# Hybrid layers of feed-forward, forgetting attention and gated linear attention

A Trainium2 kernel in Tile, and a series of changes to it. Each change is traced through the code, then its result is given.

Each layer runs a feed-forward block, a mixer and a second feed-forward block, with the residual `h` kept in SBUF for all layers. Weights other than the small `w_al` come in through `load_w` into six rotating slots and are split into a high and a low float32r part, and three TensorE matmuls per block (two for the narrow one) form the product in PSUM banks of the tags mm, pp and s. The mixer joins softmax attention with forget gates to gated linear attention, whose decays are handled by levels inside 128-token tiles and by `between` across tiles. VectorE and ScalarE evacuate PSUM, GpSimd does memsets and the power in `inv_rms`, and sync, scalar and GpSimd issue the DMAs. The framework derives all waits from tile accesses; `follows` only adds scheduling order.

## The inputs

The reference program's inputs, by name, type and shape:

~~~text
x: float32 [1, 256, 1024]
meta_tokens: float32 [16, 1024]
w_in: float32 [2, 1024, 5144]
w_alpha_up: float32 [2, 16, 256]
b_alpha: float32 [2, 256]
b_f: float32 [2, 8]
g_gla_out: float32 [2, 512]
w_fox_o: float32 [2, 512, 1024]
w_gla_o: float32 [2, 512, 1024]
w_out: float32 [2, 1024, 1024]
w_ffn1_gu: float32 [2, 1024, 5632]
w_ffn1_down: float32 [2, 2816, 1024]
w_ffn2_gu: float32 [2, 1024, 5632]
w_ffn2_down: float32 [2, 2816, 1024]
g_pre_ffn1: float32 [2, 1024]
g_post_ffn1: float32 [2, 1024]
g_pre_mix: float32 [2, 1024]
g_post_mix: float32 [2, 1024]
g_pre_ffn2: float32 [2, 1024]
g_post_ffn2: float32 [2, 1024]
~~~

## The kernel

This version passes the check below.

~~~python
from contextlib import ExitStack
import numpy as np
import concourse.bass as bass
import concourse.tile as tile
from concourse import mybir
from concourse._compat import with_exitstack
F32 = mybir.dt.float32
F32R = mybir.dt.float32r
I32 = mybir.dt.int32
AF = mybir.ActivationFunctionType
ALU = mybir.AluOpType
AX = mybir.AxisListType
P = 128
META = 16
SEQ = 256
NT = META + SEQ
D = 1024
KC = D // P
FH, FD = 8, 64
GH, GDK, GDV = 4, 64, 128
EPS = 1e-6
NEG = -1e30
LEVELS = (64, 32, 16, 8, 4, 2, 1)
WT, WS = 1024, 512
W_BUFS, S_BUFS = 6, 12
LEAD = 2
WARM = 5, 8
ONE_CHANGE = "functions of one activation table together"
V_PRE1, V_POST1, V_PREM, V_POSTM, V_PRE2, V_POST2 = 0, 8, 16, 24, 32, 40
V_GLA, V_BA, V_BF, NV = 48, 52, 54, 55
C_ID, C_MASK, C_LVL = 0, 128, 400
NC = C_LVL + 128 * (len(LEVELS) + 1)
B_SM, B_GK, B_GQ, B_FK, B_FQ, B_FV, B_GV, B_GR, B_MA, B_MB, NB_IN = 0, 1, 3, 5, 9, 13, 17, 21, 25, 33, 41
TILES = ((0, 16), (16, 128), (144, 128))
@with_exitstack
def hybrid_kernel(ctx: ExitStack, tc: tile.TileContext, xT, w_in, w_al, w_fg, w_o, w_gu1, w_dn1, w_gu2, w_dn2, w_end, g_end, vecs, consts, marks, out):
    nc = tc.nc
    depth = w_in.shape[0]
    NJ = w_gu1.shape[1] // 2
    cp = ctx.enter_context(tc.tile_pool(name="cp", bufs=1))
    wp = ctx.enter_context(tc.tile_pool(name="wp", bufs=4))
    sp = ctx.enter_context(tc.tile_pool(name="sp", bufs=2))
    ps = ctx.enter_context(tc.tile_pool(name="ps", bufs=2, space=bass.MemoryType.PSUM))
    BANKS = {"mm": 2, "pp": 2, "s": 3, "po": 1}
    def bank(tag):
        return ps.tile([P, 512], F32, tag=tag, name=tag, bufs=BANKS[tag])
    vec = cp.tile([P, depth, NV], F32, name="vec")
    nc.sync.dma_start(vec, vecs)
    h = cp.tile([P, KC, NT], F32, name="h")
    con = cp.tile([P, NC], F32, name="con")
    ident = con[:, C_ID : C_ID + P]
    cmask = con[:, C_MASK : C_MASK + NT]
    ones = cp.tile([P, P], F32, name="ones")
    nc.gpsimd.memset(ones, 1.0)
    one = ones[:, 0:1]
    nhalf = cp.tile([P, 4], F32, name="nhalf")
    nc.scalar.activation(nhalf, ones[:, 0:4], AF.Copy, scale=-0.5)
    def follows(later, earlier, why):
        tc.add_manual_dep(later.ins, earlier.ins.name,
                          mybir.DependencyInfo(mybir.DependencyClass.NoSync, mybir.DependencyReason.DATA), reason=why)
    loaded = []
    def fetch(src, n=WT, step=WT):
        w = wp.tile([P, WT], F32, tag="w", name="w", bufs=W_BUFS)
        for a in range(0, n, step):
            nc.sync.dma_start(w[:, a : min(n, a + step)], src[:, a : min(n, a + step)])
        return w
    def load_w(src, n=WT):
        return loaded.pop(0) if loaded else fetch(src, n)
    for i in range(4):
        for c in (2 * i, 2 * i + 1):
            nc.sync.dma_start(h[:, c, :], xT[:, c, :])
        loaded.append(fetch(w_gu1[0, i], step=WT if i else WS))
    nc.sync.dma_start(con, consts)
    held = []
    def split(w, a, b):
        n = b - a
        wh = wp.tile([P, WS], F32R, tag="wh", name="wh", bufs=S_BUFS)
        wl = wp.tile([P, WS], F32R, tag="wl", name="wl", bufs=S_BUFS)
        i = nc.scalar.copy(wh[:, :n], w[:, a:b])
        if held:
            held[1] += 1
            if held[1] >= S_BUFS:
                follows(i, held[0], "the operands of the products under way come first")
                held.clear()
        nc.vector.tensor_tensor(wl[:, :n], w[:, a:b], wh[:, :n].bitcast(F32), ALU.subtract)
        return wh, wl
    def split_all(w, n=WT):
        for a in range(0, n, WS):
            b = min(n, a + WS)
            yield split(w, a, b), b - a
    def mm3(o, w, col, x, start, stop):
        a, b = w[0][:, col : col + P], w[1][:, col : col + P]
        nc.tensor.matmul(o, a, x[0], start=start, stop=False)
        nc.tensor.matmul(o, a, x[1], start=False, stop=False)
        nc.tensor.matmul(o, b, x[0], start=False, stop=stop)
    def mm2(o, w, col, x, start, stop):
        a = w[0][:, col : col + P]
        nc.scalar.copy(a[:, 64:], w[1][:, col + 64 : col + P].bitcast(F32))
        nc.tensor.matmul(o, a, x[0], start=start, stop=False)
        nc.tensor.matmul(o, a, x[1], start=False, stop=stop)
    def run(items, nk, narrow=None):
        def go(w, n):
            at = 0
            parts = split_all(w, n) if not isinstance(w, list) else w
            for s, m in parts:
                for col in range(0, m, P):
                    o, x, k = items[at]
                    (mm2 if o is narrow else mm3)(o, s, col, x, k == 0, k == nk - 1)
                    at += 1
        return go
    def block(src, o, xh, xl, c0):
        w = src if isinstance(src, list) else load_w(src)
        run([(o, (xh[:, c, c0:], xl[:, c, c0:]), c) for c in range(KC)], KC)(w, WT)
    def group(srcs, outs, xh, xl, c0, narrow=None):
        for i, src in enumerate(srcs):
            items = [(o, (xh[:, c, c0:], xl[:, c, c0:]), c) for c in (2 * i, 2 * i + 1) for o in outs]
            run(items, KC, narrow)(load_w(src), WT)
    def idle(after, k):
        o = bank("s")
        for i in range(k):
            m = nc.tensor.matmul(o[:, :P], ident, ident, start=True, stop=True)
            follows(m, after, "only while there is nothing else")
    def inv_rms(parts, n, factor, warm=False):
        m = P if n % P == 0 else n // 4
        tt = range(0, n, m)
        st = bank("po")
        for i, part in enumerate(parts):
            for j, o in enumerate(tt):
                last = nc.tensor.matmul(st[:m, j : j + 1], part[:, o : o + m], one, start=i == 0 and j == 0,
                                        stop=i == len(parts) - 1, skip_group_check=True)
        if warm:
            idle(last, WARM[0])
        ms, rp = sp.tile([P, 4], F32, tag="ms", name="ms"), sp.tile([P, 4], F32, tag="rp", name="rp")
        J = len(tt)
        q = 1.0 / (factor * factor)
        nc.vector.tensor_scalar(ms[:m, :J], st[:m, :J], q / D, q * EPS, ALU.mult, ALU.add)
        nc.gpsimd.tensor_tensor(rp[:m, :J], ms[:m, :J], nhalf[:m, :J], ALU.pow)
        bc = bank("po")
        for j, o in enumerate(tt):
            last = nc.tensor.transpose(bc[:, o : o + m], rp[:m, j : j + 1].broadcast_to([m, P]), ident[:m, :m])
        if warm:
            idle(last, WARM[1])
        return bc[:, :n]
    def prep(l, gcol, c0, yg=None, rb=None):
        n = NT - c0
        xh = cp.tile([P, KC, NT], F32R, tag="xh", name="xh")
        xl = cp.tile([P, KC, NT], F32R, tag="xl", name="xl")
        for c in range(KC):
            hc = h[:, c, c0:]
            if yg is not None:
                t = sp.tile([P, NT], F32, tag="t", name="t")
                m = nc.vector.tensor_tensor(t[:, :n], yg[:, c, :n], rb, ALU.mult)
                if c == 1:
                    follows(m, a, "the first operands first")
                a = nc.vector.tensor_tensor(hc, hc, t[:, :n], ALU.add)
            g = vec[:, l, gcol + c : gcol + c + 1]
            last = nc.scalar.activation(xh[:, c, c0:], hc, AF.Copy, scale=g)
            nc.vector.scalar_tensor_tensor(xl[:, c, c0:], hc, g, xh[:, c, c0:].bitcast(F32), ALU.mult, ALU.subtract)
        if yg is not None:
            held[:] = [last, 0]
        acc = None
        for c in range(KC):
            sq = sp.tile([P, NT], F32, tag="sq", name="sq", bufs=3)
            nc.scalar.activation(sq[:, :n], h[:, c, c0:], AF.Square)
            if acc is not None:
                nc.vector.tensor_tensor(sq[:, :n], acc[:, :n], sq[:, :n], ALU.add)
            acc = sq
        bc = inv_rms([acc], n, 1.0)
        rs = sp.tile([P, NT], F32, tag="rs", name="rs", bufs=1)
        nc.scalar.copy(rs[:, c0:], bc)
        return xh, xl, rs
    class Post:
        def __init__(self, l, gcol, n):
            self.l, self.g, self.n = l, gcol, n
            self.yg = cp.tile([P, KC, NT], F32, tag="yg", name="yg")
            self.acc = None
        def gain(self, m, o):
            nc.vector.tensor_scalar(self.yg[:, m, : self.n], o, vec[:, self.l, self.g + m : self.g + m + 1], None, ALU.mult)
        def add(self, m, o):
            n = self.n
            sq = sp.tile([P, NT], F32, tag="sq", name="sq", bufs=3)
            nc.scalar.activation(sq[:, :n], o, AF.Square)
            if m == KC - 1:
                self.parts, self.last = [self.acc, sq], o
                return
            self.gain(m, o)
            if m:
                nc.vector.tensor_tensor(sq[:, :n], self.acc[:, :n], sq[:, :n], ALU.add)
            self.acc = sq
        def done(self, factor):
            rb = inv_rms(self.parts, self.n, factor, True)
            self.gain(KC - 1, self.last)
            return self.yg, rb
    PAIRS = (("mm", "mm"), ("pp", "pp"), ("s", "s"))
    def finish(fp, hh, hl):
        gb = fp.tile([P, D], F32, tag="gb", name="gb", bufs=1)
        nc.sync.dma_start(gb, g_end.broadcast_to([P, D]))
        yg = cp.tile([P, 2, D], F32, tag="yg", name="yt")
        ss = sp.tile([P, 2, 2], F32, tag="ss", name="ss")
        def gains(f, o2):
            for t, o in enumerate(o2):
                nc.vector.tensor_tensor(yg[:, t, f * WS : (f + 1) * WS], o, gb[:, f * WS : (f + 1) * WS], ALU.mult)
        for f, tag in enumerate(("mm", "pp")):
            o2 = [bank(tag) for t in range(2)]
            k = 0
            while k < NJ:
                for (wh, wl), _ in split_all(load_w(w_end[f, k // 2])):
                    for t, o in enumerate(o2):
                        a, b = (x[:, k, t * P : (t + 1) * P] for x in (hh, hl))
                        nc.tensor.matmul(o, a, wh, start=k == 0, stop=False)
                        nc.tensor.matmul(o, a, wl, start=False, stop=False)
                        nc.tensor.matmul(o, b, wh, start=False, stop=k == NJ - 1)
                    k += 1
            for t, o in enumerate(o2):
                jk = fp.tile([P, WS], F32, tag="jk", name="jk")
                nc.scalar.activation(jk, o, AF.Square, accum_out=ss[:, f, t : t + 1])
            if f == 0:
                gains(f, o2)
        r, rp = sp.tile([P, 2], F32, tag="re", name="re"), sp.tile([P, 2], F32, tag="rpe", name="rpe")
        nc.vector.tensor_tensor(r, ss[:, 0, :], ss[:, 1, :], ALU.add)
        nc.vector.tensor_scalar(r, r, 4.0 / D, 4.0 * EPS, ALU.mult, ALU.add)
        nc.gpsimd.tensor_tensor(rp, r, nhalf[:, :2], ALU.pow)
        gains(1, o2)
        for t in range(2):
            for f in range(2):
                ht = bank("mm" if t and f else "s")
                for i in range(4):
                    nc.tensor.transpose(ht[:, i * P : (i + 1) * P], h[:, 4 * f + i, META + t * P : META + (t + 1) * P], ident)
                y = yg[:, t, f * WS : (f + 1) * WS]
                nc.vector.scalar_tensor_tensor(y, y, rp[:, t : t + 1], ht, ALU.mult, ALU.add)
                (nc.scalar if f else nc.sync).dma_start(out[t, :, f * WS : (f + 1) * WS], y)
    def ffn(l, w_gu, w_dn, xh, xl, rs, gcol, c0):
        n = NT - c0
        with tc.tile_pool(name="ffn", bufs=2) as fp:
            hh = fp.tile([P, NJ, NT], F32R, tag="hh", name="hh", bufs=1)
            hl = fp.tile([P, NJ, NT], F32R, tag="hl", name="hl", bufs=1)
            def act(j, pg, pu):
                tg = fp.tile([P, NT], F32, tag="tg", name="tg")
                nc.vector.tensor_tensor(tg[:, :n], pg, rs[:, c0:], ALU.mult)
                sg = fp.tile([P, NT], F32, tag="sg", name="sg")
                nc.scalar.activation(sg[:, :n], tg[:, :n], AF.Silu)
                tu = fp.tile([P, NT], F32, tag="tu", name="tu")
                nc.vector.tensor_tensor(tu[:, :n], pu, rs[:, c0:], ALU.mult)
                hd = fp.tile([P, NT], F32, tag="hd", name="hd")
                nc.vector.tensor_tensor(hd[:, :n], sg[:, :n], tu[:, :n], ALU.mult)
                nc.scalar.copy(hh[:, j, :n], hd[:, :n])
                nc.vector.tensor_tensor(hl[:, j, :n], hd[:, :n], hh[:, j, :n].bitcast(F32), ALU.subtract)
            o4 = [bank(t)[:, :n] for t in ("mm", "mm", "pp", "pp")]
            group([w_gu[l, i] for i in range(4)], o4, xh, xl, c0)
            act(0, o4[0], o4[2])
            act(1, o4[1], o4[3])
            for j in range(2, NJ):
                o2 = [bank(t)[:, :n] for t in PAIRS[j % 3]]
                for i in range(2):
                    block(w_gu[l, 2 * j + i], o2[i], xh, xl, c0)
                act(j, *o2)
            if l == depth - 1 and w_dn is w_dn2:
                return finish(fp, hh, hl)
            post = Post(l, gcol, n)
            for m in range(KC):
                o = bank("mm" if m % 2 else "pp")[:, :n]
                for k0 in range(0, NJ, 8):
                    k1 = min(NJ, k0 + 8)
                    w = load_w(w_dn[l, m, :, k0 * P : k1 * P], (k1 - k0) * P)
                    run([(o, (hh[:, k, :n], hl[:, k, :n]), k) for k in range(k0, k1)], NJ)(w, (k1 - k0) * P)
                post.add(m, o)
            return post.done(0.5)
    att = cp.tile([P, 2, 4, P], F32, name="att")
    att0 = cp.tile([META, 2, 2, META], F32, name="att0")
    nc.gpsimd.memset(att, 0.0)
    nc.gpsimd.memset(att0, 0.0)
    def slot(hd):
        return 64 * (hd % 2) + 32 * (hd // 2)
    def operands():
        qa = cp.tile([P, FH, NT], F32, tag="qa", name="qa")
        ka = cp.tile([P, FH, NT], F32, tag="ka", name="ka")
        nc.gpsimd.memset(qa[64:96], 0.0)
        nc.gpsimd.memset(ka[64:96], 0.0)
        nc.gpsimd.dma_start(qa[64:72], marks)
        nc.gpsimd.dma_start(ka[96:104], marks)
        return qa, ka
    def mixer(l, xh, xl, rs, qa, ka, c0):
        n = NT - c0
        exps, late = [], []
        def act_exp(o, i, **k):
            exps.append(nc.scalar.activation(o, i, AF.Exp, **k))
        with tc.tile_pool(name="mix", bufs=1) as mp, tc.tile_pool(name="tmp", bufs=2) as tp:
            wal = mp.tile([16, GH * GDK], F32, name="wal")
            nc.sync.dma_start(wal, w_al[l])
            gvm = mp.tile([P, 512], F32, name="gvm")
            fvm = mp.tile([P, 4, P], F32, name="fvm")
            ptms = [mp.tile([P, SEQ], F32, name=f"ptm{i}") for i in range(2)]
            for t in (gvm, fvm, *ptms):
                nc.gpsimd.memset(t, 0.0)
            def scratch(shape, name):
                t = tp.tile([P, 1056], F32, tag="p", name=name)
                k = int(np.prod(shape))
                t = t[:, :k]
                return t.rearrange("p (a b) -> p a b", a=shape[0]) if len(shape) == 2 else t
            first = ["s", "s", "s"]
            ahead = {}
            def block_of(b, c):
                o = bank(first.pop() if first else "mm")[:, : NT - c]
                block(ahead.pop(b), o, xh, xl, c)
                return o
            o4 = [bank(t)[:, :NT] for t in ("mm", "mm", "pp", "pp")]
            group([w_in[l, i] for i in range(4)], o4, xh, xl, 0, o4[0])
            sm = mp.tile([64, NT], F32, name="sm")
            gk = mp.tile([P, 2, NT], F32, name="gk")
            gq = mp.tile([P, 2, NT], F32, name="gq")
            G = mp.tile([P, 2, NT], F32, name="G")
            nc.scalar.copy(sm, o4[0][64:128])
            nc.vector.tensor_tensor(sm, o4[0][0:64], sm, ALU.add)
            nc.vector.tensor_tensor(sm, sm, rs[0:64], ALU.mult)
            nc.vector.tensor_tensor(gk[:, 0, :], o4[1], rs, ALU.mult)
            nc.vector.tensor_tensor(gk[:, 1, :], o4[2], rs, ALU.mult)
            nc.vector.scalar_tensor_tensor(gq[:, 0, :], o4[3], GDK**-0.5, rs, ALU.mult, ALU.mult)
            def decays():
                a, b = scratch((3, NT), "lsa"), scratch((3, NT), "lsb")
                zs = [(sm[32:40], slice(32, 40), 2, V_BF)]
                for f in range(2):
                    z = bank("pp")[:, :NT]
                    nc.tensor.matmul(z, wal[:, f * P : (f + 1) * P], sm[0:16], start=True, stop=True)
                    zs.append((z, slice(0, P), f, V_BA + f))
                for z, rows, f, col in zs:
                    bias = vec[rows, l, col : col + 1]
                    nc.scalar.activation(a[rows, f, :], z, AF.Abs, bias=bias)
                    nc.vector.tensor_scalar(b[rows, f, :], z, bias, 0.0, ALU.add, ALU.min)
                parts = ((slice(32, 40), 2, 3), (slice(0, P), 0, 2))
                for rows, f0, f1 in parts:
                    e = nc.scalar.activation(a[rows, f0:f1, :], a[rows, f0:f1, :], AF.Exp, scale=-1.0)
                for rows, f0, f1 in parts:
                    follows(nc.scalar.activation(a[rows, f0:f1, :], a[rows, f0:f1, :], AF.Ln, bias=1.0), e, ONE_CHANGE)
                for rows, f0, f1 in parts:
                    nc.vector.tensor_tensor(b[rows, f0:f1, :], b[rows, f0:f1, :], a[rows, f0:f1, :], ALU.subtract)
                cf = a[32:40, 2, :]
                nc.vector.tensor_tensor_scan(cf, one[32:40].broadcast_to([8, NT]), b[32:40, 2, :], 0.0, ALU.mult, ALU.add)
                for f in range(2):
                    nc.vector.tensor_tensor_scan(G[:, f, :], one.broadcast_to([P, NT]), b[:, f, :], 0.0, ALU.mult, ALU.add)
                nf = sm[32:40]
                nc.vector.tensor_scalar(nf, cf, -1.0, None, ALU.mult)
                nc.scalar.dma_start(qa[96:104], cf.unsqueeze(1).broadcast_to([8, FH, NT]))
                nc.scalar.dma_start(ka[64:72], nf.unsqueeze(1).broadcast_to([8, FH, NT]))
            def gq1():
                o = block_of(B_GQ + 1, 0)
                nc.vector.scalar_tensor_tensor(gq[:, 1, :], o, GDK**-0.5, rs, ALU.mult, ALU.mult)
            def heads(dst, b, i, scale):
                c = 0 if scale is None else c0
                o = block_of(b, c)
                for j in range(2):
                    s = slice(64 * j, 64 * j + 64)
                    d = dst[0:64, 2 * i + j, c:]
                    if scale is None:
                        nc.vector.tensor_tensor(d, o[s], rs[s, c:], ALU.mult)
                    else:
                        nc.vector.scalar_tensor_tensor(d, o[s], scale, rs[s, c:], ALU.mult, ALU.mult)
            fv = [mp.tile([P, 512], F32, name=f"fv{i}") for i in range(2)]
            vm = mp.tile([P, 2 * META], F32, name="vm")
            nc.gpsimd.memset(vm, 0.0)
            gv = [mp.tile([m, 512], F32, name=f"gv{i}") for i, (_, m) in enumerate(TILES)]
            vts = {}
            def values(b, i):
                o = block_of(b, 0)
                vt = tp.tile([P, NT], F32, tag="vt", name="vt")
                nc.vector.tensor_tensor(vt, o, rs, ALU.mult)
                vts[b] = vt
            def turn_fox(i):
                vt = vts.pop(B_FV + i)
                for j in range(2):
                    s = slice(64 * j, 64 * j + 64)
                    nc.scalar.copy(vm[s, META * j : META * (j + 1)], vt[s, 0:META])
                t = bank("s")
                for k in range(2):
                    nc.tensor.transpose(t[:, k * P : (k + 1) * P], vt[:, 16 + k * P : 16 + (k + 1) * P], ident)
                nc.tensor.transpose(t[: 2 * META, 2 * P : 3 * P], vm, ident)
                for k in range(2):
                    nc.scalar.copy(fv[k][:, i * P : (i + 1) * P], t[:, k * P : (k + 1) * P])
                nc.scalar.copy(fvm[: 2 * META, i, :], t[: 2 * META, 2 * P : 3 * P])
            def turn_gla(i):
                vt = vts.pop(B_GV + i)
                t = bank("s")
                for k, (o, m) in enumerate(TILES):
                    nc.tensor.transpose(t[:m, k * P : (k + 1) * P], vt[:, o : o + m], ident)
                nc.scalar.copy(gvm[slot(i) : slot(i) + META, i * P : (i + 1) * P], t[:META, :P])
                for k, (o, m) in enumerate(TILES):
                    if k or not c0:
                        nc.scalar.copy(gv[k][:, i * P : (i + 1) * P], t[:m, k * P : (k + 1) * P])
            gr = mp.tile([P, 4, NT], F32, name="gr")
            ag = cp.tile([P, KC, NT], F32, tag="yg", name="ag")
            late_tiles = {}
            def gate_b(i):
                if not i:
                    late_tiles["bg"] = cp.tile([P, KC, NT], F32, tag="qa", name="bg")
                gate(late_tiles["bg"], B_MB + i, i)
            def sigmoid(o, i):
                late.append(nc.scalar.activation(o, i, AF.Sigmoid))
            def gate(dst, b, i):
                o = block_of(b, c0)
                nc.vector.tensor_tensor(dst[:, i, :n], o, rs[:, c0:], ALU.mult)
                if dst is gr:
                    sg = tp.tile([P, NT], F32, tag="sg", name="sg")
                    sigmoid(sg[:, :n], gr[:, i, :n])
                    nc.vector.scalar_tensor_tensor(gr[:, i, :n], gr[:, i, :n], vec[:, l, V_GLA + i : V_GLA + i + 1],
                                                   sg[:, :n], ALU.mult, ALU.mult)
                else:
                    sigmoid(dst[:, i, :n], dst[:, i, :n])
            def head_rows(x, hd):
                return x[64 * (hd % 2) : 64 * (hd % 2) + 64, hd // 2]
            def second(x, L):
                return x.rearrange("p (b u l) -> p b u l", u=2, l=L)[:, :, 1, :]
            Es = {}
            def level(i):
                L = LEVELS[i]
                o = 0 if 2 * L <= META else META
                E = tp.tile([P, 2, NT], F32, tag="E", name="E")
                Es[i] = E
                def halves(x):
                    if o == 0:
                        v = x.rearrange("p f (b u l) -> p (f b) u l", u=2, l=L)
                        return v[:, :, 0, :], v[:, :, 1, :]
                    v = x[:, :, o:].rearrange("p f (b u l) -> p f b u l", u=2, l=L)
                    return v[:, :, :, 0, :], v[:, :, :, 1, :]
                g0, g1 = halves(G)
                e0, e1 = halves(E)
                ref = g0[..., L - 1 : L].broadcast_to(list(g0.shape))
                nc.vector.tensor_tensor(e0, ref, g0, ALU.subtract)
                nc.vector.tensor_tensor(e1, g1, ref, ALU.subtract)
                act_exp(E[:, :, o:], E[:, :, o:], scale=1.0 / 16)
                nc.vector.tensor_tensor(e0, e0, halves(gk)[0], ALU.mult)
                nc.vector.tensor_tensor(e1, e1, halves(gq)[1], ALU.mult)
            def products(i):
                L = LEVELS[i]
                E = Es.pop(i)
                pp = [bank("pp") for r in range(2)]
                meta = not c0 and 2 * L <= META
                if L >= 32:
                    nb = P // (2 * L)
                    for hd in range(GH):
                        r, hh = hd % 2, hd // 2
                        x = head_rows(E, hd)
                        for k in range(2):
                            q = 2 * k + hh
                            for b in range(nb):
                                s = TILES[k + 1][0] + 2 * L * b
                                nc.tensor.matmul(pp[r][2 * L * b : 2 * L * b + L, q * L : (q + 1) * L], x[:, s : s + L],
                                                 x[:, s + L : s + 2 * L], start=True, stop=True)
                    for r in range(2):
                        for b in range(nb):
                            s = slice(2 * L * b, 2 * L * b + L)
                            nc.scalar.copy(att[s, r, :, 2 * L * b + L : 2 * L * (b + 1)],
                                           pp[r][s, : 4 * L].rearrange("p (q t) -> p q t", q=4))
                    return
                mask = con[:, C_LVL + i * P : C_LVL + (i + 1) * P].bitcast(I32)
                for hd in range(GH):
                    r, hh = hd % 2, hd // 2
                    x = head_rows(E, hd)
                    for k in range(2):
                        o = TILES[k + 1][0]
                        q = 2 * k + hh
                        nc.tensor.matmul(pp[r][:, q * 64 : q * 64 + 64].rearrange("p (b l) -> p b l", l=L), x[:, o : o + P],
                                         second(x[:, o : o + P], L), start=True, stop=True)
                    if meta:
                        nc.tensor.matmul(pp[r][:META, 256 + hh * 8 : 264 + hh * 8].rearrange("p (b l) -> p b l", l=L),
                                         x[:, :META], second(x[:, :META], L), start=True, stop=True)
                for r in range(2):
                    for o, m, w, nq, c in ((att, P, P, 4, 0), (att0, META, META, 2, 256)):
                        if o is att0 and not meta:
                            continue
                        nb = w // (2 * L)
                        dst = o[:, r].rearrange("p q (b u l) -> p q b u l", u=2, l=L)[:, :, :, 1, :]
                        msk = second(mask[:m, :w], L).unsqueeze(1).broadcast_to([m, nq, nb, L])
                        src = pp[r][:m, c : c + nq * w // 2].rearrange("p (q b l) -> p q b l", q=nq, l=L)
                        nc.vector.copy_predicated(dst, msk, src)
            def diagonal():
                pp = [bank("pp") for r in range(2)]
                p0 = [bank("s") for r in range(2)] if not c0 else None
                i = len(LEVELS)
                mask = con[:, C_LVL + i * P : C_LVL + (i + 1) * P].bitcast(I32)
                for hd in range(GH):
                    r, hh = hd % 2, hd // 2
                    xk, xq = head_rows(gk, hd), head_rows(gq, hd)
                    for k in range(2):
                        o = TILES[k + 1][0]
                        q = 2 * k + hh
                        nc.tensor.matmul(pp[r][:, q * P : (q + 1) * P], xk[:, o : o + P], xq[:, o : o + P], start=True, stop=True)
                    if not c0:
                        nc.tensor.matmul(p0[r][:META, hh * META : (hh + 1) * META], xk[:, :META], xq[:, :META], start=True, stop=True)
                for r in range(2):
                    nc.vector.copy_predicated(att[:, r], mask.unsqueeze(1).broadcast_to([P, 4, P]),
                                              pp[r].rearrange("p (q t) -> p q t", q=4))
                    if not c0:
                        nc.vector.copy_predicated(att0[:, r], mask[:META, :META].unsqueeze(1).broadcast_to([META, 2, META]),
                                                  p0[r][:META, : 2 * META].rearrange("p (q t) -> p q t", q=2))
            am = mp.tile([P, 2 * P], F32, name="am")
            abc = mp.tile([P, 2, 2, P], F32, name="abc")
            ex = None
            def between_decays():
                nonlocal ex
                ex = scratch((2, 528), "ex")
                r1 = G[:, :, 15:16]
                r2 = G[:, :, 143:144]
                nc.vector.tensor_tensor(ex[:, :, 0:256], G[:, :, 16:272], r1.broadcast_to([P, 2, 256]), ALU.subtract)
                nc.vector.tensor_tensor(ex[:, :, 256:384], G[:, :, 144:272], r2.broadcast_to([P, 2, 128]), ALU.subtract)
                nc.vector.tensor_tensor(ex[:, :, 384:400], r1.broadcast_to([P, 2, 16]), G[:, :, 0:16], ALU.subtract)
                nc.vector.tensor_tensor(ex[:, :, 400:528], r2.broadcast_to([P, 2, 128]), G[:, :, 16:144], ALU.subtract)
                act_exp(ex, ex, scale=1.0 / 16)
                nc.vector.tensor_tensor(ex[:, :, 0:256], ex[:, :, 0:256], gq[:, :, 16:272], ALU.mult)
                nc.vector.tensor_tensor(ex[:, :, 256:384], ex[:, :, 256:384], gq[:, :, 144:272], ALU.mult)
                nc.vector.tensor_tensor(ex[:, :, 384:528], ex[:, :, 384:528], gk[:, :, 0:144], ALU.mult)
            def between():
                pm, pb = [bank("pp") for r in range(2)], [bank("s") for r in range(2)]
                for hd in range(GH):
                    r, hh = hd % 2, hd // 2
                    x = head_rows(ex, hd)
                    nc.tensor.matmul(pm[r][slot(hd) : slot(hd) + 32, : 2 * P], x[:, 384:416], x[:, : 2 * P], start=True, stop=True)
                for hd in range(GH):
                    r, hh = hd % 2, hd // 2
                    x = head_rows(ex, hd)
                    nc.tensor.matmul(pb[r][:, hh * P : (hh + 1) * P], x[:, 400:528], x[:, 2 * P : 3 * P], start=True, stop=True)
                for r in range(2):
                    nc.scalar.copy(am[64 * r : 64 * r + 64], pm[r][64 * r : 64 * r + 64, : 2 * P])
                    nc.scalar.copy(abc[:, r], pb[r][:, : 2 * P].rearrange("p (q t) -> p q t", q=2))
            ofh = mp.tile([P, 4, NT], F32R, name="ofh")
            ofl = mp.tile([P, 4, NT], F32R, name="ofl")
            soft, turned = {}, {}
            SEGS = ((16, 144, 0), (144, 272, 144))
            def scores(b):
                p = scratch((2, 416), "p")
                mn = tp.tile([P, 4], F32, tag="mn", name="mn")
                s4 = tp.tile([P, 4], F32, tag="s4", name="s4")
                for r in range(2):
                    hd = 2 * b + r
                    s = bank("s")
                    for q0, e, c in SEGS:
                        nc.tensor.matmul(s[:, c : c + e], qa[:104, hd, q0:e], ka[:104, hd, 0:e], start=True, stop=True)
                    for k, (q0, e, c) in enumerate(SEGS):
                        i = 2 * r + k
                        nc.vector.tensor_tensor_reduce(out=p[:, r, c : c + e], in0=s[:, c : c + e], in1=cmask[:, NT - e :], scale=-1.0,
                                                       scalar=3e38, op0=ALU.add, op1=ALU.min, accum_out=mn[:, i : i + 1])
                        act_exp(p[:, r, c : c + e], p[:, r, c : c + e], bias=mn[:, i : i + 1], scale=-1.0, accum_out=s4[:, i : i + 1])
                nc.vector.reciprocal(s4, s4)
                for r in range(2):
                    for k, (q0, e, c) in enumerate(SEGS):
                        i = 2 * r + k
                        nc.vector.tensor_scalar(p[:, r, c : c + e], p[:, r, c : c + e], s4[:, i : i + 1], None, ALU.mult)
                pk = tp.tile([P, 2, 2, META], F32, tag="pk", name="pk")
                nc.scalar.copy(pk, p[:, :, 0:288].rearrange("p r (k x) -> p k r x", k=2)[:, :, :, :META])
                soft[b] = p, pk
            def turn_scores(b):
                p, pk = soft.pop(b)
                pt = tp.tile([P, 2, 384], F32, tag="pt", name="pt")
                ptm = ptms[b % 2]
                for r in range(2):
                    t = bank("s")
                    for k, c in enumerate((16, 160, 288)):
                        nc.tensor.transpose(t[:, k * P : (k + 1) * P], p[:, r, c : c + P], ident)
                    nc.tensor.transpose(t[: 2 * META, 384:512], pk[:, r].rearrange("p a b -> p (a b)"), ident)
                    if r:
                        nc.scalar.copy(pt[:, r, :], t[:, :384])
                    else:
                        nc.vector.tensor_copy(pt[:, r, :], t[:, :384])
                    nc.scalar.copy(ptm[: 2 * META, r * P : (r + 1) * P], t[: 2 * META, 384:512])
                turned[b] = pt, ptm
            def weigh(b):
                pt, ptm = turned.pop(b)
                o = bank("po")
                nc.tensor.matmul(o[:, :SEQ], fvm[:, b, :], ptm, start=True, stop=False)
                for r in range(2):
                    s = slice(64 * r, 64 * r + 64)
                    v = slice(b * P + 64 * r, b * P + 64 * r + 64)
                    nc.tensor.matmul(o[s, :SEQ], fv[0][:, v], pt[:, r, 0:256], start=False, stop=False)
                    nc.tensor.matmul(o[s, P:SEQ], fv[1][:, v], pt[:, r, 256:384], start=False, stop=True)
                d = slice(META - c0, n)
                nc.scalar.copy(ofh[:, b, d], o[:, :SEQ])
                nc.vector.tensor_tensor(ofl[:, b, d], o[:, :SEQ], ofh[:, b, d].bitcast(F32), ALU.subtract)
            pm = mp.tile([META, FH, META], F32, name="pm")
            def meta_scores():
                s = bank("s")[:META, : FH * META].rearrange("p (h k) -> p h k", h=FH)
                for hd in range(FH):
                    nc.tensor.matmul(s[:, hd, :], qa[:104, hd, :META], ka[:104, hd, :META], start=True, stop=True)
                one_mask = cmask[:META, 144:160].unsqueeze(1).broadcast_to([META, FH, META])
                nc.vector.tensor_tensor(pm, s, one_mask, ALU.add)
                mx = tp.tile([META, FH], F32, tag="mmx", name="mmx")
                sums = tp.tile([META, FH], F32, tag="msm", name="msm")
                def every(x):
                    return x.unsqueeze(2).broadcast_to([META, FH, META])
                nc.vector.tensor_reduce(mx, pm, AX.X, ALU.max)
                nc.vector.tensor_tensor(pm, pm, every(mx), ALU.subtract)
                act_exp(pm, pm)
                nc.vector.tensor_reduce(sums, pm, AX.X, ALU.add)
                nc.vector.reciprocal(sums, sums)
                nc.vector.tensor_tensor(pm, pm, every(sums), ALU.mult)
            def meta_weigh():
                t = bank("s")
                for b in range(4):
                    nc.tensor.transpose(t[: 2 * META, b * META : (b + 1) * META], pm[:, 2 * b : 2 * b + 2, :].rearrange("p a b -> p (a b)"), ident[:META, :META])
                pmT = tp.tile([2 * META, 4 * META], F32, tag="pmT", name="pmT", bufs=1)
                nc.scalar.copy(pmT, t[: 2 * META, : 4 * META])
                o = bank("s")
                for b in range(4):
                    nc.tensor.matmul(o[:, b * META : (b + 1) * META], fvm[: 2 * META, b, :], pmT[:, b * META : (b + 1) * META], start=True, stop=True)
                o = o[:, : 4 * META].rearrange("p (b q) -> p b q", b=4)
                nc.scalar.copy(ofh[:, :, :META], o)
                nc.vector.tensor_tensor(ofl[:, :, :META], o, ofh[:, :, :META].bitcast(F32), ALU.subtract)
            ogh = ogl = None
            normed = {}
            def heads_view(t):
                return t.rearrange("p a b -> p (a b)")[:, : GH * P].rearrange("p (h t) -> p h t", h=GH)
            def gla_values(k):
                m = TILES[k][1]
                o = bank("po")
                if k:
                    nc.tensor.matmul(o, am[:, (k - 1) * P : k * P], gvm, start=True, stop=False, skip_group_check=True)
                o = o[:m].rearrange("p (h v) -> p h v", h=GH)
                for hd in range(GH):
                    r, hh = hd % 2, hd // 2
                    terms = {0: [(att0[:, r, hh, :], 0)],
                             1: [(att[:, r, hh, :], 1)],
                             2: [(abc[:, r, hh, :], 1), (att[:, r, 2 + hh, :], 2)]}[k]
                    for i, (a, kv) in enumerate(terms):
                        nc.tensor.matmul(o[:, hd, :], a, gv[kv][:, hd * P : (hd + 1) * P], start=not k, stop=i == len(terms) - 1, skip_group_check=True)
                ss = tp.tile([P, 4], F32, tag="ss", name="ss")
                for hd in range(GH):
                    jk = tp.tile([P, P], F32, tag="jk", name="jk")
                    nc.scalar.activation(jk[:m], o[:, hd, :], AF.Square, accum_out=ss[:m, hd : hd + 1])
                nc.vector.tensor_scalar(ss[:m], ss[:m], 1.0 / GDV, EPS, ALU.mult, ALU.add)
                nc.gpsimd.tensor_tensor(ss[:m], ss[:m], nhalf[:m], ALU.pow)
                on = heads_view(tp.tile([P, 2, NT], F32, tag="E", name="on"))
                nc.vector.tensor_tensor(on[:m], o, ss[:m].unsqueeze(2).broadcast_to([m, GH, P]), ALU.mult)
                normed[k] = on
            def gla_gate(k):
                nonlocal ogh, ogl
                if ogh is None:
                    og = cp.tile([P, 8, NT], F32R, tag="ka", name="ogs")
                    ogh, ogl = og[:, 0:4], og[:, 4:8]
                o, m = TILES[k]
                on = normed.pop(k)
                t = bank("s").rearrange("p (h t) -> p h t", h=GH)[:, :, :m]
                for hd in range(GH):
                    nc.tensor.transpose(t[:, hd, :], on[:m, hd, :], ident[:m, :m])
                og = heads_view(tp.tile([P, 2, NT], F32, tag="E", name="og"))
                d = slice(o - c0, o - c0 + m)
                nc.vector.tensor_tensor(og[:, :, :m], t, gr[:, :, d], ALU.mult)
                nc.scalar.copy(ogh[:, :, d], og[:, :, :m])
                nc.vector.tensor_tensor(ogl[:, :, d], og[:, :, :m], ogh[:, :, d].bitcast(F32), ALU.subtract)
            proj = [(gq1,)]
            for i in range(4):
                proj += [(heads, ka, B_FK + i, i, None), (heads, qa, B_FQ + i, i, FD**-0.5), (values, B_FV + i, i)]
            proj += [(values, B_GV + i, i) for i in range(4)]
            proj += [(gate, gr, B_GR + i, i) for i in range(4)]
            for i in range(KC):
                proj += [(gate, ag, B_MA + i, i), (gate_b, i)]
            extra = {}
            order = [B_GQ + 1 if f is gq1 else B_MB + a[0] if f is gate_b else next(x for x in a if isinstance(x, int)) for f, *a in proj]
            def at(i, f, *a):
                extra.setdefault(i, []).append((f, *a))
            at(1, decays)
            for b in range(4):
                at(5 + 3 * b, turn_fox, b)
                at(5 + 3 * b, scores, b)
                at(6 + 3 * b, turn_scores, b)
                at(7 + 3 * b, weigh, b)
            for i in range(len(LEVELS)):
                at(6 + 2 * i, level, i)
                at(7 + 2 * i, products, i)
            at(20, diagonal)
            if not c0:
                at(13, meta_scores)
                at(16, meta_weigh)
            at(19, between_decays)
            at(21, between)
            for i in range(4):
                at(15 + i, turn_gla, i)
            ks = (1, 2) if c0 else (0, 1, 2)
            for i, k in enumerate(ks):
                at(23 + 2 * i, gla_values, k)
                at(25 + 2 * i, gla_gate, k)
            for i, (f, *a) in enumerate(proj):
                while order and len(ahead) < LEAD:
                    b = order.pop(0)
                    ahead[b] = list(split_all(load_w(w_in[l, b])))
                for g, *b in extra.pop(i, ()):
                    g(*b)
                f(*a)
            assert not extra
            bg = late_tiles["bg"]
            yh = cp.tile([P, KC, NT], F32R, tag="xh", name="yh")
            yl = cp.tile([P, KC, NT], F32R, tag="xl", name="yl")
            for m in range(KC):
                o2 = [bank(t)[:, :n] for t in PAIRS[m % 3]]
                items = [(o, (x[0][:, k, :n], x[1][:, k, :n]), k) for o, x in zip(o2, ((ofh, ofl), (ogh, ogl))) for k in range(4)]
                run(items, 4)(load_w(w_fg[l, m]), WT)
                nc.vector.tensor_tensor(ag[:, m, :n], ag[:, m, :n], o2[0], ALU.mult)
                nc.vector.tensor_tensor(bg[:, m, :n], bg[:, m, :n], o2[1], ALU.mult)
                nc.vector.tensor_tensor(ag[:, m, :n], ag[:, m, :n], bg[:, m, :n], ALU.add)
                nc.scalar.copy(yh[:, m, :n], ag[:, m, :n])
                nc.vector.tensor_tensor(yl[:, m, :n], ag[:, m, :n], yh[:, m, :n].bitcast(F32), ALU.subtract)
            for a in late:
                follows(a, exps[-1], ONE_CHANGE)
            post = Post(l, V_POSTM, n)
            o4 = [bank(t)[:, :n] for t in ("mm", "mm", "pp", "pp")]
            group([w_o[l, i] for i in range(4)], o4, yh[:, :, :n], yl[:, :, :n], 0)
            for m, o in enumerate(o4):
                post.add(m, o)
            for m in range(4, KC):
                o = bank("s")[:, :n]
                block(w_o[l, m], o, yh[:, :, :n], yl[:, :, :n], 0)
                post.add(m, o)
            return post.done(1.0)
    yg = rb = None
    for l in range(depth):
        c0 = META if l == depth - 1 else 0
        x = prep(l, V_PRE1, 0, yg, rb)
        qa, ka = operands()
        yg, rb = ffn(l, w_gu1, w_dn1, *x, V_POST1, 0)
        x = prep(l, V_PREM, 0, yg, rb)
        yg, rb = mixer(l, *x, qa, ka, c0)
        x = prep(l, V_PRE2, c0, yg, rb)
        post = ffn(l, w_gu2, w_dn2, *x, V_POST2, c0)
        if post:
            yg, rb = post
def blocks(w):
    k, m = w.shape
    return np.ascontiguousarray(w.reshape(k // P, P, m // P, P).transpose(2, 1, 0, 3)).reshape(m // P, P, k)
def grouped(b, first):
    g = b[list(first)].reshape(4, P, 4, 2, P).transpose(2, 1, 3, 0, 4).reshape(4, P, WT)
    return np.concatenate([g, np.delete(b, list(first), axis=0)])
def gu_blocks(w):
    b = blocks(w)
    nj = b.shape[0] // 2
    rest = np.stack([b[:nj], b[nj:]], axis=1)[2:].reshape(-1, P, WT)
    return np.concatenate([b[[0, 1, nj, nj + 1]], rest])
def in_blocks(w):
    sizes = (512, 512, 512, 8, 256, 256, 512, 16, 512, 1024, 1024)
    at = np.concatenate([[0], np.cumsum(sizes)])
    fq, fk, fv, ff, gq, gk, gv, ga, gr, ma, mb = (w[:, a:b] for a, b in zip(at[:-1], at[1:]))
    small = np.zeros((w.shape[0], P), w.dtype)
    small[:, 0:16] = small[:, 64:80] = ga
    small[:, 32:40] = small[:, 96:104] = ff
    return blocks(np.concatenate([small, gk, gq, fk, fq, fv, gv, gr, ma, mb], axis=1))
def constants():
    c = np.zeros((P, NC), np.float32)
    c[:, C_ID : C_ID + P] = np.eye(P)
    i, k = np.arange(P)[:, None], np.arange(NT)[None, :]
    c[:, C_MASK : C_MASK + NT] = np.where(k <= 144 + i, 0.0, NEG)
    s, t = np.arange(P)[:, None], np.arange(P)[None, :]
    for n, L in enumerate(LEVELS):
        c[:, C_LVL + n * P : C_LVL + (n + 1) * P] = (s // (2 * L) == t // (2 * L)) & (s % (2 * L) < L) & (t % (2 * L) >= L)
    n = len(LEVELS)
    c[:, C_LVL + n * P : C_LVL + (n + 1) * P] = np.eye(P)
    return c
def pack(x, meta_tokens, w_in, w_alpha_up, b_alpha, b_f, g_gla_out, w_fox_o, w_gla_o, w_out, w_ffn1_gu, w_ffn1_down,
         w_ffn2_gu, w_ffn2_down, g_pre_ffn1, g_post_ffn1, g_pre_mix, g_post_mix, g_pre_ffn2, g_post_ffn2):
    depth = w_in.shape[0]
    seq = np.concatenate([meta_tokens, x[0]], axis=0)
    xT = np.ascontiguousarray(seq.reshape(NT, KC, P).transpose(2, 1, 0))
    vecs = np.zeros((P, depth, NV), np.float32)
    for col, g in ((V_PRE1, g_pre_ffn1), (V_POST1, g_post_ffn1), (V_PREM, g_pre_mix), (V_POSTM, g_post_mix),
                   (V_PRE2, g_pre_ffn2), (V_POST2, g_post_ffn2), (V_GLA, g_gla_out), (V_BA, b_alpha)):
        vecs[:, :, col : col + g.shape[1] // P] = g.reshape(depth, -1, P).transpose(2, 0, 1)
    vecs[32:40, :, V_BF] = b_f.T
    def each(f, *ws):
        return np.stack([f(*(w[l] for w in ws)) for l in range(depth)])
    return {
        "xT": xT,
        "w_in": each(lambda w: grouped(in_blocks(w), range(4)), w_in),
        "w_al": np.ascontiguousarray(w_alpha_up),
        "w_fg": each(lambda a, b: np.concatenate([blocks(a), blocks(b)], axis=2), w_fox_o, w_gla_o),
        "w_o": each(lambda w: grouped(blocks(w), range(4)), w_out),
        "w_gu1": each(lambda w: grouped(gu_blocks(w), range(4)), w_ffn1_gu),
        "w_dn1": each(blocks, w_ffn1_down),
        "w_gu2": each(lambda w: grouped(gu_blocks(w), range(4)), w_ffn2_gu),
        "w_dn2": each(blocks, w_ffn2_down),
        "w_end": np.ascontiguousarray(w_ffn2_down[-1].reshape(-1, 2, P, 2, WS).transpose(3, 0, 2, 1, 4)).reshape(2, -1, P, WT),
        "g_end": np.ascontiguousarray(g_post_ffn2[-1:]),
        "vecs": vecs,
        "consts": constants(),
        "marks": np.ascontiguousarray(np.broadcast_to(np.eye(FH, dtype=np.float32)[:, :, None], (FH, FH, NT))),
    }
def kernel(**inputs):
    import concourse.bacc as bacc
    from concourse.bass_utils import run_bass_kernel_spmd
    arrays = pack(**{k: np.asarray(v) for k, v in inputs.items()})
    nc = bacc.Bacc("TRN2", target_bir_lowering=False, num_devices=1)
    args = [nc.dram_tensor(f"in_{k}", a.shape, mybir.dt.from_np(a.dtype), kind="ExternalInput").ap() for k, a in arrays.items()]
    args.append(nc.dram_tensor("out_0", (2, P, D), F32, kind="ExternalOutput").ap())
    with tile.TileContext(nc, schedule_with_timeline_sim=True) as tc:
        hybrid_kernel(tc, *args)
    r = run_bass_kernel_spmd(nc, [{f"in_{k}": a for k, a in arrays.items()}], core_ids=[0])
    return r.results[0]["out_0"].reshape(1, SEQ, D)
~~~

## The check

Each version is built for the chip and then run in the instruction-level simulator with its race detector on. The run must end, and the outputs must be finite and agree with the reference within bounds. A version can fail by a data race (a PSUM bank conflict among them), a semaphore race, a deadlock, NaN or inf, wrong values, a read of memory that it has not written, or a refusal by the build. The simulator fills memory that was never written with NaN and refuses most reads of bytes that still belong to an earlier tile. Tile gives a tile its slot at its first write; tiles of one tag take their slots in the order in which the code first writes them, while other ready work may be reordered; a deadlock over slots is found when the kernel is built.

## Change 1, to the kernel above

~~~diff
--- before.py
+++ after.py
@@ -53,6 +53,8 @@
     ones = cp.tile([P, P], F32, name="ones")
     nc.gpsimd.memset(ones, 1.0)
     one = ones[:, 0:1]
+    ms = cp.tile([P, 4], F32, name="ms")
+    nc.gpsimd.memset(ms, 1.0)
     nhalf = cp.tile([P, 4], F32, name="nhalf")
     nc.scalar.activation(nhalf, ones[:, 0:4], AF.Copy, scale=-0.5)
     def follows(later, earlier, why):
@@ -121,23 +123,24 @@
             m = nc.tensor.matmul(o[:, :P], ident, ident, start=True, stop=True)
             follows(m, after, "only while there is nothing else")
     def inv_rms(parts, n, factor, warm=False):
-        m = P if n % P == 0 else n // 4
-        tt = range(0, n, m)
+        tt = [(o, min(P, n - o)) for o in range(0, n, P)]
+        J = len(tt)
         st = bank("po")
         for i, part in enumerate(parts):
-            for j, o in enumerate(tt):
+            for j, (o, m) in enumerate(tt):
                 last = nc.tensor.matmul(st[:m, j : j + 1], part[:, o : o + m], one, start=i == 0 and j == 0,
-                                        stop=i == len(parts) - 1, skip_group_check=True)
+                                 stop=i == len(parts) - 1, skip_group_check=True)
         if warm:
             idle(last, WARM[0])
-        ms, rp = sp.tile([P, 4], F32, tag="ms", name="ms"), sp.tile([P, 4], F32, tag="rp", name="rp")
-        J = len(tt)
+        rp = sp.tile([P, 4], F32, tag="rp", name="rp")
         q = 1.0 / (factor * factor)
-        nc.vector.tensor_scalar(ms[:m, :J], st[:m, :J], q / D, q * EPS, ALU.mult, ALU.add)
-        nc.gpsimd.tensor_tensor(rp[:m, :J], ms[:m, :J], nhalf[:m, :J], ALU.pow)
+        for m, a, b in ((P, 0, n // P), (n % P, n // P, J)):
+            if m and b > a:
+                nc.vector.tensor_scalar(ms[:m, a:b], st[:m, a:b], q / D, q * EPS, ALU.mult, ALU.add)
+        nc.gpsimd.tensor_tensor(rp[:, :J], ms[:, :J], nhalf[:, :J], ALU.pow)
         bc = bank("po")
-        for j, o in enumerate(tt):
-            last = nc.tensor.transpose(bc[:, o : o + m], rp[:m, j : j + 1].broadcast_to([m, P]), ident[:m, :m])
+        for j, (o, m) in enumerate(tt):
+            last = nc.tensor.matmul(bc[:, o : o + m], rp[:m, j : j + 1].broadcast_to([m, P]), ident[:m, :m], start=True, stop=True)
         if warm:
             idle(last, WARM[1])
         return bc[:, :n]
~~~

inv_rms now cuts its columns into pieces of at most P, keeps ms as one tile preset to 1.0, raises all 128 partitions to the power, and spreads rp with a plain matmul. Two things are to be checked: whether every element of ms[:, :J] that the pow reads is written and finite, and whether the single start=True matmul into st covers every partition and column accumulated later.

With `n` 272 the list `tt` is (0, 128), (128, 128), (256, 16) and `J` is 3; with `n` 256 it is the first two and `J` is 2. The loop over `((P, 0, n // P), (n % P, n // P, J))` writes `ms[:128, 0:2]` and, for 272, `ms[:16, 2:3]`, reading exactly the parts of `st` that the matmuls wrote. The other 112 rows of column 2 hold the 1.0 of `nc.gpsimd.memset(ms, 1.0)`. So the pow reads only written, finite elements.

In `st`, `start` is true only at i = 0, j = 0, where `m` is 128. By the Trainium skill's PSUM page such a matmul clears the written-bits of the whole 2 KiB bank on every quadrant it writes, here all four. Column 1 and rows 0 to 15 of column 2 then overwrite with the first part, and a second part adds.

In `bc` each `start=True` clears bits, not data, and the column ranges are disjoint. Multiplying by `ident[:m, :m]` puts `rp[c]` in column c of every row, as required.

Verdict: it passes the check.

Result: the version passed the check.

## Change 2, on top of change 1

~~~diff
--- before.py
+++ after.py
@@ -499,29 +499,29 @@
             ex = None
             def between_decays():
                 nonlocal ex
-                ex = scratch((2, 528), "ex")
+                ex = scratch((2, 416), "ex")
                 r1 = G[:, :, 15:16]
                 r2 = G[:, :, 143:144]
-                nc.vector.tensor_tensor(ex[:, :, 0:256], G[:, :, 16:272], r1.broadcast_to([P, 2, 256]), ALU.subtract)
-                nc.vector.tensor_tensor(ex[:, :, 256:384], G[:, :, 144:272], r2.broadcast_to([P, 2, 128]), ALU.subtract)
-                nc.vector.tensor_tensor(ex[:, :, 384:400], r1.broadcast_to([P, 2, 16]), G[:, :, 0:16], ALU.subtract)
-                nc.vector.tensor_tensor(ex[:, :, 400:528], r2.broadcast_to([P, 2, 128]), G[:, :, 16:144], ALU.subtract)
+                nc.vector.tensor_tensor(ex[:, :, 0:128], G[:, :, 16:144], r1.broadcast_to([P, 2, 128]), ALU.subtract)
+                nc.vector.tensor_tensor(ex[:, :, 128:256], G[:, :, 144:272], r2.broadcast_to([P, 2, 128]), ALU.subtract)
+                nc.vector.tensor_tensor(ex[:, :, 256:272], r1.broadcast_to([P, 2, 16]), G[:, :, 0:16], ALU.subtract)
+                nc.vector.tensor_tensor(ex[:, :, 272:416], r2.broadcast_to([P, 2, 144]), G[:, :, 0:144], ALU.subtract)
                 act_exp(ex, ex, scale=1.0 / 16)
                 nc.vector.tensor_tensor(ex[:, :, 0:256], ex[:, :, 0:256], gq[:, :, 16:272], ALU.mult)
-                nc.vector.tensor_tensor(ex[:, :, 256:384], ex[:, :, 256:384], gq[:, :, 144:272], ALU.mult)
-                nc.vector.tensor_tensor(ex[:, :, 384:528], ex[:, :, 384:528], gk[:, :, 0:144], ALU.mult)
+                nc.vector.tensor_tensor(ex[:, :, 256:272], ex[:, :, 256:272], gk[:, :, 0:16], ALU.mult)
+                nc.vector.tensor_tensor(ex[:, :, 272:416], ex[:, :, 272:416], gk[:, :, 0:144], ALU.mult)
             def between():
                 pm, pb = [bank("pp") for r in range(2)], [bank("s") for r in range(2)]
                 for hd in range(GH):
                     r, hh = hd % 2, hd // 2
                     x = head_rows(ex, hd)
-                    nc.tensor.matmul(pm[r][slot(hd) : slot(hd) + 32, : 2 * P], x[:, 384:416], x[:, : 2 * P], start=True, stop=True)
-                for hd in range(GH):
-                    r, hh = hd % 2, hd // 2
-                    x = head_rows(ex, hd)
-                    nc.tensor.matmul(pb[r][:, hh * P : (hh + 1) * P], x[:, 400:528], x[:, 2 * P : 3 * P], start=True, stop=True)
+                    for k in range(2):
+                        q = 2 * k + hh
+                        nc.tensor.matmul(pm[r][:META, q * P : (q + 1) * P], x[:, 256 + 16 * k : 272 + 16 * k],
+                                         x[:, k * P : (k + 1) * P], start=True, stop=True)
+                    nc.tensor.matmul(pb[r][:, hh * P : (hh + 1) * P], x[:, 288:416], x[:, P : 2 * P], start=True, stop=True)
                 for r in range(2):
-                    nc.scalar.copy(am[64 * r : 64 * r + 64], pm[r][64 * r : 64 * r + 64, : 2 * P])
+                    nc.scalar.copy(am[:, r], pm[r][:META].rearrange("p (q t) -> p q t", q=4))
                     nc.scalar.copy(abc[:, r], pb[r][:, : 2 * P].rearrange("p (q t) -> p q t", q=2))
             ofh = mp.tile([P, 4, NT], F32R, name="ofh")
             ofl = mp.tile([P, 4, NT], F32R, name="ofl")
~~~

The change lays ex out in 416 columns, computes its decays against r1 and r2 in new ranges, and rewrites the matmuls and copies of between to match. Two things are to be checked: whether each slice of ex read in between pairs key and query factors with the same reference, and whether the copy into am[:, r] fits am's shape and the layout gla_values reads with gvm.

Columns 0:128 of `ex` hold queries 16 to 143 against `r1`, 128:256 queries 144 to 271 against `r2`, 256:272 meta keys against `r1`, and 272:416 keys 0 to 143 against `r2`. In `between`, k = 0 pairs 256:272 with 0:128, both on `r1`. k = 1 pairs 272:288 with 128:256, both on `r2`, and `pb` pairs 288:416, keys 16 to 143, with the same queries. Every pair shares its reference.

`am` is still `mp.tile([P, 2 * P], F32, name="am")`. `am[:, r]` is thus one column over 128 partitions, while `pm[r][:META].rearrange("p (q t) -> p q t", q=4)` spans 16 partitions of 512 elements. By the Trainium skill's SBUF page an instruction has one count of active channels, so this copy cannot be expressed.

There is a second fault: `gla_values` contracts `am[:, (k - 1) * P : k * P]` with `gvm`, whose four heads' values start at rows `slot(i)`, which are 0, 64, 32 and 96, and so are not all at rows 0 to 15. The copy is traced at step 21 and `gla_values` from step 23, so the build ends at the copy.

Verdict: the build refuses it.

Result: the version was refused by the build.

~~~text
AssertionError: tensor_copy partition size mismatch: AP[0] has 128 partitions, AP[1] has 16 partitions
  line 791, in kernel: hybrid_kernel(tc, *args)
  line 720, in hybrid_kernel: yg, rb = mixer(l, *x, qa, ka, c0)
  line 686, in mixer: g(*b)
  line 524, in between: nc.scalar.copy(am[:, r], pm[r][:META].rearrange("p (q t) -> p q t", q=4))
~~~

## Change 3, to the kernel above

~~~diff
--- before.py
+++ after.py
@@ -269,6 +269,11 @@
     att0 = cp.tile([META, 2, 2, META], F32, name="att0")
     nc.gpsimd.memset(att, 0.0)
     nc.gpsimd.memset(att0, 0.0)
+    gvm = cp.tile([P, 512], F32, name="gvm")
+    fvm = cp.tile([P, 4, P], F32, name="fvm")
+    ptms = [cp.tile([P, SEQ], F32, name=f"ptm{i}") for i in range(2)]
+    for t in (gvm, fvm, *ptms):
+        nc.gpsimd.memset(t, 0.0)
     def slot(hd):
         return 64 * (hd % 2) + 32 * (hd // 2)
     def operands():
~~~

The change allocates and zeroes gvm, fvm and ptms in cp before the layers, and leaves the mixer's own tiles of those names in place. Two things are to be checked: whether SBUF has room for both sets of tiles beside the other pools, and whether every use of gvm, fvm and ptms inside mixer refers to a tile zeroed before its first read.

In bytes per partition, `cp` holds six tags of 8,704 (`h`, xh, xl, yg, qa, ka), `con` 5,696, `att` 4,096, and 784 in `ones`, `att0` and `nhalf`: 62,800, plus 220 per layer for `vec`. `wp` takes 6 x 4,096 + 24 x 2,048 = 73,728, and `sp` at least 6 x 1,088 = 6,528. The pool "mix" sums to 41,792, its own `gvm`, `fvm` and `ptms` included. The pool "tmp" sums to 25,312, of which p is 8,448, pt 6,144 and E 4,352.

All five are open at once in the mixer and need over 210,160. The Trainium skill's SBUF page gives about 208 KiB usable, so fewer than about 2,700 bytes are spare. The new tiles add 2,048 + 2,048 + 2 x 1,024 = 6,144 to `cp`. After `cp`, `wp`, `sp` and "mix" fewer than about 22,000 bytes remain for "tmp".

Inside `mixer` the three names are assigned again, so every use there refers to the tiles zeroed by its own loop. The new set is never read, yet its space leaves "tmp" without room.

Verdict: the build refuses it.

Result: the version was refused by the build.

~~~text
ValueError: Not enough space for pool "tmp" with 24.8125 kb per partition, max_allocated=0 in MemoryType.SB. There was 20.5625 kb per partition left
  Pool allocated at kernel.py:292
  line 793, in kernel: hybrid_kernel(tc, *args)
~~~

## Change 4, to the kernel above

~~~diff
--- before.py
+++ after.py
@@ -381,10 +381,8 @@
                 t = bank("s")
                 for k, (o, m) in enumerate(TILES):
                     nc.tensor.transpose(t[:m, k * P : (k + 1) * P], vt[:, o : o + m], ident)
-                nc.scalar.copy(gvm[slot(i) : slot(i) + META, i * P : (i + 1) * P], t[:META, :P])
                 for k, (o, m) in enumerate(TILES):
-                    if k or not c0:
-                        nc.scalar.copy(gv[k][:, i * P : (i + 1) * P], t[:m, k * P : (k + 1) * P])
+                    nc.scalar.copy(gv[k][:, i * P : (i + 1) * P], t[:m, k * P : (k + 1) * P])
             gr = mp.tile([P, 4, NT], F32, name="gr")
             ag = cp.tile([P, KC, NT], F32, tag="yg", name="ag")
             late_tiles = {}
~~~

The change drops the copy from t into gvm in turn_gla, and makes the copy into gv[k] unconditional. Two things are to be checked: whether gv[0] can be written from t[:m] in a layer where c0 is META, and whether gvm holds at rows slot(i) the values that gla_values multiplies by am.

`gv` is built in every layer from `TILES`, so `gv[0]` is a [16, 512] tile whatever `c0` is. The transposes in `turn_gla` fill `t[:m, k * P : (k + 1) * P]` for all three k, so `t[:16, 0:128]` is written before it is copied. Where `c0` is `META`, `ks` is (1, 2) and the terms use `gv[1]` and `gv[2]` only. The extra copy is sound and unread there.

`gvm` had one writer after its memset, the dropped copy to rows `slot(i)` of columns `i * P`. All 128 rows now stay 0.0. In `gla_values`, for k = 1 and 2, `nc.tensor.matmul(o, am[:, (k - 1) * P : k * P], gvm, start=True, stop=False, skip_group_check=True)` yields zero everywhere.

The other terms are `att`, keys inside a tile, and `abc`, keys 16 to 143 for the last tile. No other product carries the 16 meta tokens' values into tiles 1 and 2 of the linear attention. All four heads lose that sum at all 256 output positions; everything is finite, and the result is wrong.

Verdict: it gives wrong values.

Result: the version gave wrong values.

~~~text
output 0 (1, 256, 1024): relative error 2.224e-01 (under 2e-2 is asked for); farthest at (0, 0, 984): 7.032083034515381 for -9.620855331420898
~~~
